# A change to a kernel

A Trainium2 kernel in raw Bass. Each change is traced through the code before it is run; then its result is given, and at the end why.

## The inputs

From the reference program:

~~~python
D_MODEL = 1024
BATCH = 1
SEQ = 256
DEPTH = 2
DEC_BATCH = 8
DEC_SEQ = 8
PAST_LEN = 2048
PAGE_SIZE = 128
BRANCH_W = D_MODEL
N_BRANCH = 3
D_FF = ((8 * D_MODEL // 3 + 127) // 128) * 128
CHUNK = 128
EPS = 1e-6
RET_HEADS = 8
RET_DK = BRANCH_W // RET_HEADS
RET_DV = BRANCH_W // RET_HEADS
RET_GN_EPS = 1e-5
ROPE_BASE = 10000.0
SSM_HEADDIM = 64
SSM_HEADS = BRANCH_W // SSM_HEADDIM
SSM_GROUPS = 2
SSM_STATE = 128
CONV_W = 4
CONV_DIM = BRANCH_W + 2 * SSM_GROUPS * SSM_STATE
RWKV_HEADDIM = 64
RWKV_HEADS = BRANCH_W // RWKV_HEADDIM
LORA_W = 64
LORA_A = 64
LORA_G = 128
RWKV_PROJ = 3 * BRANCH_W + LORA_W + LORA_A + LORA_G
RWKV_GN_EPS = 64e-5
N_MEM = 256
X_HEADS = 4
X_HEAD_DIM = D_MODEL // X_HEADS
RET_PROJ = 4 * BRANCH_W
SSM_PROJ = BRANCH_W + CONV_DIM + SSM_HEADS
GATE_PROJ = N_BRANCH * D_MODEL
PROJ = RET_PROJ + SSM_PROJ + RWKV_PROJ + GATE_PROJ
PROJ_SPLITS = [RET_PROJ, RET_PROJ + SSM_PROJ, RET_PROJ + SSM_PROJ + RWKV_PROJ]
~~~

The reference program's inputs, by name, type and shape:

~~~text
x_prompt: float32 [1, 256, 1024]
x_sample: float32 [8, 8, 1024]
mem_prompt: float32 [1, 256, 1024]
state_ret: float32 [2, 8, 8, 128, 128]
state_ssm: float32 [2, 8, 16, 64, 128]
state_conv: float32 [2, 8, 3, 1536]
state_rwkv: float32 [2, 8, 16, 64, 64]
state_shift: float32 [2, 8, 1, 3328]
cache_mem_k: float32 [2, 8, 256, 4, 256]
cache_mem_v: float32 [2, 8, 256, 4, 256]
ffa_norm: float32 [2, 1024]
ffa_w1: float32 [2, 1024, 2816]
ffa_w3: float32 [2, 1024, 2816]
ffa_w2: float32 [2, 2816, 1024]
mix_norm: float32 [2, 1024]
w_in: float32 [2, 1024, 13072]
ssm_conv_w: float32 [2, 4, 1536]
ssm_conv_b: float32 [2, 1536]
ssm_dt_bias: float32 [2, 16]
ssm_a_log: float32 [2, 16]
ssm_d: float32 [2, 16]
ssm_norm: float32 [2, 1024]
rwkv_mu: float32 [2, 3328]
rwkv_w0: float32 [2, 1024]
rwkv_w_w2: float32 [2, 64, 1024]
rwkv_a0: float32 [2, 1024]
rwkv_w_a2: float32 [2, 64, 1024]
rwkv_w_g2: float32 [2, 128, 1024]
rwkv_k_k: float32 [2, 1024]
rwkv_k_a: float32 [2, 1024]
rwkv_r_k: float32 [2, 16, 64]
rwkv_lnx_g: float32 [2, 1024]
rwkv_lnx_b: float32 [2, 1024]
w_branch: float32 [2, 3, 1024, 1024]
w_out: float32 [2, 1024, 1024]
xattn_norm: float32 [2, 1024]
mem_norm: float32 [2, 1024]
xattn_wq: float32 [2, 1024, 1024]
xattn_wk: float32 [2, 1024, 1024]
xattn_wv: float32 [2, 1024, 1024]
xattn_wo: float32 [2, 1024, 1024]
ffb_norm: float32 [2, 1024]
ffb_w1: float32 [2, 1024, 2816]
ffb_w3: float32 [2, 1024, 2816]
ffb_w2: float32 [2, 2816, 1024]
final_norm: float32 [1024]
~~~

## The kernel

This version passes the check below. Parts that the changes do not touch are left out, as marked.

~~~python
from contextlib import ExitStack, nullcontext
import math
import numpy as np
import concourse.bass as bass
from concourse import mybir
from concourse.alu_op_type import AluOpType as ALU
F32, F32R = mybir.dt.float32, mybir.dt.float32r
ACT = mybir.ActivationFunctionType
AX_X = mybir.AxisListType.X
P = 128
D = 1024
KT = D // P
L = 2
TP = 256
NS, SL = 8, 8
T = TP + NS * SL
DFF = 2816
FT = DFF // P
# ... lines 19 to 23 left out
CB = 12
# ... lines 25 to 44 left out
BASE = {}
# ... lines 46 to 62 left out
TOKQ = [0, 1, 8, 7]
# ... lines 64 to 67 left out
def constants():
# ... lines 69 to 74 left out
    pos = np.concatenate([np.arange(TP), np.tile(PAST + np.arange(SL), NS)]).astype(np.float32)
# ... lines 76 to 82 left out
    same = s // SL == t // SL
# ... lines 84 to 92 left out
    c["seqcol"] = two(np.arange(64)[:, None] // SL == np.arange(NS)[None, :])
    seqrow = (np.arange(NS)[:, None] == np.arange(64)[None, :] // SL)
    c["seqrow"] = np.tile(seqrow.reshape(1, -1), (P, 1))
    c["own4"] = i[:, None] % 32 // SL == np.arange(4)[None, :]
# ... lines 97 to 99 left out
    r[:TP:C64] = 0
    r[TP::SL] = 0
    c["reset64"] = np.tile(r, (P, 1))
    r = np.ones(T)
    r[:TP:P] = 0
    r[TP::SL] = 0
    c["reset128"] = np.tile(r, (P, 1))
    lg = np.log1p(-np.exp2(-5.0 - np.arange(8, dtype=np.float64)))
    c["kdec"] = np.exp((P - 1.0 - i)[:, None] * lg[None, :])
    c["s_kdec"] = np.exp((SL - 1.0 - i % SL)[:, None] * lg[None, :])
    c["sdec"] = np.tile(np.exp(P * lg), (P, 1))
    c["s_sdec"] = np.tile(np.exp(SL * lg), (P, 1))
    return c
def ret_constants():
# ... lines 114 to 119 left out
    ds = np.where((i >= j) & (i // SL == j // SL), np.exp(np.maximum(i - j, 0) * h), 0.0) * dk
# ... lines 121 to 147 left out
    def mark(self, ins, marks, name):
        value = marks.hit(name)
        ins.then_inc(marks.sem, 1)
        self.eng.wait_ge(marks.sem, value)
# ... lines 152 to 172 left out
def rwkv_steps(engine):
    out = []
    for c in range(NCH + 1):
        def add(name, eng):
            if eng == engine:
                out.extend((c, name, g) for g in GROUPS)
        if engine == "P":
            out.extend((c, name, g) for g in GROUPS for name in ("tokens", "products"))
        if engine == "V":
            out.extend((c, name, g) for g in GROUPS for name in ("lower", "masked"))
        add("tokens", "A")
        if c and engine == "A":
            out.extend((c - 1, "scaled", g) for g in GROUPS)
        for m in levels_of(c):
# ... lines 187 to 189 left out
            add(("x", m), "V")
            if c < NCH and engine == "P" and m in RHS_AT:
                out.extend((c, name, RHS_AT.index(m)) for name in ("cross", "rhs"))
        if c == NCH:
            add("read", "P")
            add("reads", "V")
            if engine == "P":
                out.extend((c, name, g) for g in GROUPS for name in ("cross", "rhs"))
        add("g", "A")
        add("solve", "P")
        add("sa", "A")
        add("out", "P")
        if c < NCH:
            add("y", "A")
        add("done", "V")
    if engine == "V":
        out += two_ahead("only", "updated", KT)
    if engine == "P":
# ... lines 208 to 214 stand in the diff
                    (tb, "read"), (tb, "y", 2), (tb, "y", 3)]
            out += [(tb, "update")] if tb < 2 else []
            out += [(tb, "yt")]
        if engine == "V":
            out += [(tb, "tr"), (tb, "xw")] + [(tb, "score", q) for q in range(4)] + [(tb, "y")]
            out += [(tb, "state"), (tb + 1, "cumd")] if tb < 2 else []
            out += [("only", 0), ("only", 1)] if tb == 2 else []
            out += [(tb, "yf")] + (["cm"] if tb == 1 else [])
        if engine == "A":
            out += [(tb, "exp", 0), (tb, "exp", 1), (tb, "tr"), (tb, "exp", 2), (tb, "exp", 3)]
    if engine == "P":
        out += [("update", 0), "sum"] + [("update", j) for j in range(1, 4)]
    if engine == "V":
        out += ["gate", ("updated", 0), ("updated", 1), ("only", 2), ("updated", 2), ("updated", 3), ("only", 3),
                "done"] + [("updated", t) for t in range(4, NS)]
    if engine == "A":
        out += ["z", "sq", "root"]
    return out
def ret_steps(engine):
    if engine == "A":
        return ["silu"] + [("tr", tb) for tb in range(3)]
    out = ["qd"] if engine == "V" else []
    out += [("tr", tb) for tb in range(3)]
    steps = [(tb, q) for tb in range(3) for q in range(2)]
    for m in range(6):
        out += [(*steps[m], "score")]
        out += [(*steps[m - 1], "out")] if 0 < m < 5 else []
        out += ["qm"] if m == 2 and engine == "V" else []
    out += [("only", 0), ("only", 1)] if engine == "V" else []
    out += [("read", 0), ("read", 1), (2, 0, "out"), (2, 1, "out")]
    for j in range(4):
        out += [("update", j)] + ([("only", j + 2)] if engine == "V" and j < 2 else [])
    return out
UNITS = [("p", t, hd) for t in range(2) for hd in range(NX)] + [("s", b, 0) for b in SAMPLES]
def att_steps(engine):
    n, four = len(UNITS), 2 * NX + 3
    out = {"P": [("v", 0), ("v", 1), ("s", 0), ("s", 1)], "V": [("max", 0), ("max", 1), ("p", 0), ("p", 1)],
           "A": [("v", 0), ("v", 1), ("exp", 0), ("exp", 1)]}[engine]
    for u in range(n + 1):
        if engine == "P":
            out += [s for s in (("t", u), ("s", u + 2), ("o", u - 1)) if 0 <= s[1] < n]
            out += [("turn", four)] if u == four + 2 else []
        if engine == "V":
# ... lines 258 to 262 left out
        if engine == "A":
            out += [("t", u)] if u < n else []
            out += [("exp", u + 2)] if u + 2 < n else []
    out += {"P": [("turn", n - 1)], "V": [("ot", n - 1), ("o", n - 1)], "A": []}[engine]
    return out
def build(nc, ins, outs):
    with ExitStack() as ctx:
        def sem(name):
            return ctx.enter_context(nc.semaphore(name))
# ... lines 272 to 286 left out
        gp = ctx.enter_context(nc.psum_tensor("gemm_banks", [P, RING, 512], F32))
        mp = ctx.enter_context(nc.psum_tensor("mixer_banks", [P, 4, 512], F32))
        def bank(k):
            return mp[:, k, :] if k < 4 else gp[:, k - 4, :]
# ... lines 291 to 293 left out
        def sum_spans():
            return [mp[:].rearrange("p a b -> p (a b)"), gp[:, 0, :]]
        class Region:
            def __init__(self, at=0, end=AW):
                self.at, self.end = at, end
            def __call__(self, *dims):
# ... lines 300 to 303 left out
                return split(v, *dims)
        def split(v, *dims):
            if len(dims) < 2:
                return v
            names = "abcdef"[:len(dims)]
            return v.rearrange(f"p ({' '.join(names)}) -> p {' '.join(names)}", **dict(zip(names, dims)))
        def K(name, lo=0, hi=P):
            a, n = CONST[name]
            return const[lo:hi, a:a + n]
        def PR(name, i=0, parts=P):
            a, _ = PF[name]
            if isinstance(i, int):
                return par[0:parts, a + i:a + i + 1]
            return par[0:parts, bass.ds(i + a, 1)]
        def rep(v, n):
            return v.unsqueeze(1).to_broadcast([v.shape[0], n, v.shape[1]])
        def head_rows(hh):
            return slice(64 * hh, 64 * hh + 64)
        def each(v, n):
            return v.unsqueeze(len(v.shape)).to_broadcast([*v.shape, n])
# ... lines 324 to 342 left out
        gates = [split(arena[:, gates_at + j * KT * T:gates_at + (j + 1) * KT * T], KT, T) for j in (1, 2, 0)]
# ... lines 344 to 362 left out
        S = split(flat(mixed)[:, 24 * T:24 * T + KT * C64], KT, C64)
# ... lines 364 to 376 left out
        XX, KR = R(2, 2, 4, C64), R(KT, 2, C64)
# ... lines 378 to 401 left out
        dts = R(10, T)
        rb = split(flat(dts)[:, 0:KT * T], KT, T)
        tok = R(3, 4, 16)
# ... lines 405 to 413 left out
        dg = R(NS + 2, 16)
# ... lines 415 to 417 left out
        cumd = split(spare[:, 0:16 * P], 16, P)
        edge, edge_part, new_s, new_p = (split(spare[:, a:a + n * CB], CB, *d) for a, n, d in (
            (16 * P, 24, (NS, 3)), (16 * P + 24 * CB, 16, (NS, 2)), (16 * P + 40 * CB, 24, (NS, 3)), (16 * P + 64 * CB, 3, (3,))))
        one_cum = dts[0:48, 4]
        R = Region(AW - KT * T - CB * (NS + 1) * 3, AW - KT * T)
        conv_s = R(CB, NS, 3)
# ... lines 424 to 440 left out
        chunk_done, psum_free = sem("chunk_done"), sem("psum_free")
        w_here = [sem(f"weights_here{s}") for s in range(RING)]
        weights_high, weights_split, high_used = sem("weights_high"), sem("weights_split"), sem("high_used")
        gated, own_act, own_dve = sem("gated"), sem("own_act"), sem("own_dve")
# ... lines 445 to 447 left out
        rw_saved = sem("rw_saved")
# ... lines 449 to 453 left out
        def arrived(eng, layer, name, count=None):
            s, whole = dma[name]
            eng.wait_ge(s, layer * whole + (whole if count is None else 16 * count))
            eng.sem_inc(waits_taken, 1)
# ... lines 458 to 476 left out
        rw = {e: marks(f"rwkv_{n}", rwkv_steps(e)) for e, n in (("P", "products"), ("V", "vector"), ("A", "copies"))}
# ... lines 478 to 484 left out
        ss = {e: marks(f"ssd_{n}", ssd_steps(e)) for e, n in (("P", "products"), ("V", "vector"), ("A", "scalar"))}
        rt = {e: marks(f"ret_{n}", ret_steps(e)) for e, n in (("P", "products"), ("V", "vector"), ("A", "scalar"))}
        gate_open = marks("gate_sigmoids", [0, 1, 2])
        at = {e: marks(f"att_{n}", att_steps(e)) for e, n in (("P", "products"), ("V", "vector"), ("A", "scalar"))}
        layer_sems = ([chunk_done, psum_free, weights_high, weights_split, high_used, gated, acts_high, acts_low, squared, own_act, own_dve] + w_here + [blocks_zeroed, rw_saved] + fill_stored
# ... lines 490 to 574 left out
        def _(pool):
# ... lines 576 to 578 left out
            def weights(i, unit, pos):
# ... lines 580 to 582 left out
                nc.gpsimd.tensor_tensor(w_low[:, slot], ring[:, pos % RING, 0:D], w_high[:, slot].bitcast(F32),
                                        ALU.subtract).then_inc(weights_split, 1)
# ... lines 585 to 590 left out
            with pool.Fori(0, L) as l:
# ... lines 592 to 602 left out
                pool.dma_start(conv_s, ins["conv"][l]).then_inc(dma["conv_here"][0], 16)
# ... lines 604 to 610 left out
                        pool.wait_ge(rw["V"].sem, rw["V"].value[(c, "done", g)])
                    for b in (2 * c, 2 * c + 1):
                        pool.dma_start(sample_state(b), ins["rwkv"][l, b]).then_inc(dma["rwkv_states_here"][0], 16)
                pool.wait_ge(rw["A"].sem, rw["A"].value[(NCH - 1, "scaled", GROUPS[-1])])
                n += save(outs["p_rwkv"][l], S)
                fill("fill_rwkv", PREP_FILLS + AHEAD, 19)
                pool.wait_ge(rw["V"].sem, rw["V"].value[("updated", KT - 1)])
# ... lines 618 to 622 left out
                pool.sem_inc(rw_saved, 1)
# ... lines 624 to 631 left out
                pool.wait_ge(cv_first.sem, cv_first.value[CB - 1])
# ... lines 633 to 637 left out
                pool.wait_ge(ss["V"].sem, ss["V"].value[(1, "state")])
                n += save(outs["p_ssm"][l], sst)
                for t, b in enumerate(IN_PAIRS):
                    if t == NS // 2:
                        pool.wait_ge(ss["V"].sem, ss["V"].value["done"])
                        pool.dma_start(outs["ssd"], rb).then_inc(dma["ssd_stored"][0], 16)
                    pool.wait_ge(ss["V"].sem, ss["V"].value[("updated", t)])
# ... lines 645 to 652 left out
                pool.wait_ge(rt["V"].sem, rt["V"].value[(1, 1, "out")])
# ... lines 654 to 663 left out
                    pool.wait_ge(rt["V"].sem, rt["V"].value[("update", j)])
# ... lines 665 to 687 left out
                pool.wait_ge(at["P"].sem, at["P"].value[("v", 1)])
# ... lines 689 to 694 left out
                    pool.wait_ge(at["P"].sem, at["P"].value[("s", 2 * NX + b - 6)])
                    load_k(b)
                for b in (5, 6, 7):
                    pool.wait_ge(at["P"].sem, at["P"].value[("o", 2 * NX + b - 5)])
# ... lines 699 to 706 left out
        def _(pe):
# ... lines 708 to 787 left out
            def second_ff(seg):
                b, g0 = BASE[seg], gate_base[seg]
                for c in range(FT):
                    pe.wait_ge(weights_high, RANK[b] + c + 1)
                    slot = (RANK[b] + c) % AHEAD
                    here = [(j, *divmod(c * KT + j, FT)) for j in range(KT)]
# ... lines 794 to 812 left out
            def need(m, name):
                pe.wait_ge(m.sem, m.value[name])
# ... lines 815 to 988 left out
            def ssd():
# ... lines 990 to 1006 left out
                def cum(tb, q):
# ... lines 1008 to 1013 left out
                    here = bank(4 + q % 2)[0:n, :].rearrange("p (a b) -> p a b", b=P)[:, :, 0:n]
# ... lines 1015 to 1256 left out
                for name, u in att_steps("P"):
# ... lines 1258 to 1262 left out
            mm(mp[:, 0, 0:T], K("ones"), nsq[:, 1], start=False, stop=True).then_inc(layer_sums, 1)
# ... lines 1264 to 1293 left out
        def _(act_):
            A_ = Engine(act_, own_act)
            f = nc.scalar.activation
            def need(m, name):
                act_.wait_ge(m.sem, m.value[name])
# ... lines 1299 to 1301 left out
            def weights(i, unit, pos):
                s, slot = pos % RING, RANK[pos] % AHEAD
                act_.wait_ge(w_here[s], i * (16 * unit // RING) + 16 * (pos // RING + 1))
                if RANK[pos] >= AHEAD:
                    act_.wait_ge(high_used, i * unit + (RANK[pos] - AHEAD + 1))
                f(w_high[:, slot], ring[:, s, 0:D], ACT.Copy).then_inc(weights_high, 1)
# ... lines 1308 to 1312 left out
            def high_parts(tag, src, full=None):
                if tag != "ffa":
                    act_.wait_ge(chunk_done, BASE[PAIRS[tag]])
# ... lines 1316 to 1320 left out
            def norm(tag):
                nc.scalar.preload_act_table_set("natural_log_exp_and_others")
                if tag == "ffa":
                    act_.wait_ge(layer_sums, layer + 1)
# ... lines 1325 to 1327 left out
            def square(seg, sq, i, evacuations):
                act_.wait_ge(psum_free, RING + BASE[seg] + evacuations)
# ... lines 1330 to 1334 left out
            def silus(seg):
                b, g0 = BASE[seg], gate_base[seg]
                def silu(i, c):
                    act_.wait_ge(chunk_done, i * RING + (b + c + 1))
# ... lines 1339 to 1341 left out
                    act_.wait_ge(psum_free, i * RING + (RING + b + c + 2))
                    f(act_high[:, i * 2 + c // 2, :], act[:, i * 2 + c // 2, :], ACT.Copy).then_inc(acts_high, 1)
# ... lines 1344 to 1349 left out
                act_.wait_ge(gated, g0 + FT)
# ... lines 1351 to 1360 left out
            def fill(seg, count):
                for c in range(filled[seg], filled[seg] + count):
                    i, pos = FILLS[seg] + c, BASE[seg] + c
                    act_.wait_ge(chunk_done, pos + 1)
                    if i >= STAGES:
                        act_.wait_ge(fill_stored[i % STAGES], 16 * (i // STAGES))
                    f(stage[:, i % STAGES], fill_bank(seg, c), ACT.Copy).then_inc(psum_free, 1)
                    weights(0, RING, pos + AHEAD)
                filled[seg] += count
            def rwkv_columns():
                b = BASE["rwkv"]
                nc.scalar.preload_act_table_set("sigmoid_and_others")
                def gates(i):
                    need(lora_mm, i)
                    A_(f(LW[:, i], bank(0)[:, 0:T], ACT.Sigmoid, bias=PR("w0", i)))
                    A_(f(Aa[:, i], bank(1)[:, 0:T], ACT.Sigmoid, bias=PR("a0", i)))
                    A_(f(rw_g[:, i], bank(2)[:, 0:T], ACT.Copy))
                    A_.mark(f(gain[:, i], Aa[:, i], ACT.Identity, bias=one_less[:, i:i + 1], scale=PR("k_a", i)), lora_act, i)
                def keys(i):
                    act_.wait_ge(psum_free, RING + b + 3 + i)
                    A_(f(Bt[:, i], kk_[:, i], ACT.Copy, scale=PR("k_k", i)))
                    square = f(E3[:, i], kk_[:, i], ACT.Square, scale=PR("k_k", i))
                    A_.mark(square, pre_a, ("squares", i // 4)) if i % 4 == 3 else A_(square)
                for c in range(RT):
                    if c == 2:
                        act_.wait_ge(psum_free, RING + b + 2)
# ... lines 1387 to 1393 left out
                    if c == 16:
                        nc.scalar.preload_act_table_set("exp_and_others")
                        need(pre_v, "c")
                        A_.mark(f(E, LW, ACT.Exp, scale=-math.exp(-0.5)), pre_a, "e")
                    if c == 17:
                        A_.mark(f(LW, LW, ACT.Exp, scale=math.exp(-0.5)), pre_a, "e3")
                        nc.scalar.preload_act_table_set("natural_log")
                    if c == 19:
                        need(pre_v, ("kkmax", 1))
                        A_(f(E3, E3, ACT.Ln, scale=float(1 << 20)))
                    if c == 20:
                        nc.scalar.preload_act_table_set("exp_and_others")
                        A_.mark(f(E3, E3, ACT.Exp, bias=K("eps")[:, 3:4], scale=-0.5), pre_a, "norms")
# ... lines 1407 to 1409 left out
            def gate_copy(c):
                act_.wait_ge(chunk_done, BASE["gates"] + c + 1)
                if c == 6:
                    need(rt["V"], ("only", 3))
                f(gates[0][:, c], gate_bank(c), ACT.Copy).then_inc(psum_free, 1)
            def rw_headnorm(sq, root, eps):
# ... lines 1416 to 1421 left out
                A_(f(r0_, b0, ACT.Ln, bias=eps, scale=1.0 / hsize["rw"]))
                A_(f(r1_, b1, ACT.Ln, bias=eps, scale=1.0 / hsize["rw"]))
                A_(f(b0, r0_, ACT.Exp, scale=-0.5))
                A_.mark(f(b1, r1_, ACT.Exp, scale=-0.5), hn_a, ("rw", "root"))
                fill("fill_rwkv", 3)
            def ret_headnorm(sq, root, eps):
# ... lines 1428 to 1438 left out
                A_(f(r1_, b1, ACT.Ln, bias=eps, scale=1.0 / hsize["ret"]))
                A_.mark(f(r0_, b0, ACT.Ln, bias=eps, scale=1.0 / hsize["ret"]), hn_a, ("ret", "logs"))
                A_.mark(f(root, root, ACT.Exp, scale=-0.5), hn_a, ("ret", "root"))
# ... lines 1442 to 1447 left out
            def rwkv():
                fill("fill_rwkv", PREP_FILLS - 4)
                need(pre_v, "done")
                act_.wait_ge(blocks_zeroed, 1)
                V, A, M = rw["V"], rw["A"], rw["P"]
                for c in range(NCH + 1):
# ... lines 1454 to 1458 left out
                    for g in GROUPS:
# ... lines 1460 to 1462 left out
                        f(Vc[:, gs], vt, ACT.Copy)
                        if c < NCH:
                            f(Ktok[:, gs], kt, ACT.Copy)
                            need(V, (c, "lower", g))
                            A_.mark(f(Btok[:, gs], bt, ACT.Copy, scale=-1.0), A, (c, "tokens", g))
                        else:
                            f(Ktokbd[0:64, gs, 64:128], kt[0:64], ACT.Copy)
                            f(Ktokbd[64:128, gs, 0:64], kt[64:128], ACT.Copy)
                            need(V, (c, "lower", g))
                            f(Btokbd[0:64, gs, 0:64], bt[0:64], ACT.Copy, scale=-1.0)
                            A_.mark(f(Btokbd[64:128, gs, 64:128], bt[64:128], ACT.Copy, scale=-1.0), A, (c, "tokens", g))
                    for g in GROUPS if c else ():
                        need(V, (c - 1, "done", g))
                        for p in range(4 * g, 4 * g + 4):
                            ins_ = f(S[:, p], S[:, p], ACT.Copy, scale=pend[:, p, c - 1:c])
                        A_.mark(ins_, A, (c - 1, "scaled", g))
                    for g in GROUPS:
                        need(M, (c, "rhs", g))
                        A_.mark(f(Gc[:, 4 * g:4 * g + 4], four(g, 0, 256), ACT.Copy), A, (c, "g", g))
                    for g in GROUPS:
                        need(M, (c, "solve", g))
                        A_.mark(f(SAc[:, 4 * g:4 * g + 4], four(g, 2, 0), ACT.Copy), A, (c, "sa", g))
                    for g in GROUPS if c < NCH else ():
                        need(M, (c, "out", g))
                        A_.mark(f(Bt[:, 4 * g:4 * g + 4, tc], four(g, 1, 256), ACT.Copy), A, (c, "y", g))
                rw_headnorm(E, E3, K("eps")[:, 2:3])
            def ssm_columns():
                V, A = ss["V"], ss["A"]
                b = BASE["ssm"]
                silus_at = {4: (0,), 5: (1, 2), 6: (3,), **{c: (c - 2,) for c in range(7, 13)}, 13: (11,)}
                silus_at[6] = (3, 4)
                silus_at[7] = (5,)
# ... lines 1495 to 1500 stand in the diff
                        need(cv_v, i)
                        A_.mark(f(xc[:, i], filtered[:, i % 4], ACT.Silu), cv_a, i)
                for c in range(1 + CB):
                    if AHEAD <= c < 1 + CB - AHEAD:
                        weights(0, RING, b + c + AHEAD)
# ... lines 1506 to 1512 stand in the diff
                            act_.wait_ge(cv_a.sem, cv_a.value[i - 4])
                        A_(f(new_p[:, i], here[:, TP - 3:TP], ACT.Copy))
                        A_(f(new_s[:, i], in_samples(here)[:, :, SL - 3:SL], ACT.Copy))
                        A_.mark(f(filtered[:, i % 4], here[:, 0:T], ACT.Identity, bias=PR("conv_b", i), scale=PR("conv_w", 3 * CB + i)),
# ... lines 1517 to 1530 stand in the diff
                act_.wait_ge(psum_free, evacuated["ssm"])
                silus(1 + CB)
                nc.scalar.preload_act_table_set("exp_and_others")
            def ssd():
                V, A, M = ss["V"], ss["A"], ss["P"]
                need(cv_v, CB - 1)
                A_.mark(f(cumd[32:48], each(K("ident", 32, 48)[:, 32:48], P), ACT.Copy, scale=-1.0), A, "negated")
                fill("fill_ssd", 1)
                for tb, (c0, n) in enumerate(TBS):
                    fill("fill_ssd", 1)
                    for q in range(4):
                        if q == 2:
                            need(V, (tb, "tr"))
                            A_.mark(f(btok[0:n], bank(2)[0:n, 0:2 * P].rearrange("p (a b) -> p a b", b=P), ACT.Copy), A, (tb, "tr"))
                        need(M, (tb, "cum", q))
                        if q >= 2:
                            need(V, (tb, "score", q - 2))
                        here, s = bank(4 + q % 2)[0:n, :].rearrange("p (a b) -> p a b", b=P)[:, :, 0:n], seg[0:n, q % 2, :, 0:n]
                        A_(f(s, here, ACT.Relu, scale=-1.0))
                        A_.mark(f(s, s, ACT.Exp, scale=-1.0), A, (tb, "exp", q))
                        if q % 2:
                            fill("fill_ssd", 1)
                    if tb == 2:
                        arrived(act_, layer, "z_back")
# ... lines 1555 to 1562 left out
            def retention():
                V, A, M = rt["V"], rt["A"], rt["P"]
                arrived(act_, layer, "vg_back")
                act_.wait_ge(psum_free, evacuated["ret"])
                A_.mark(f(qkvg[:, 24:32], qkvg[:, 24:32], ACT.Silu), A, "silu")
                for tb, (c0, n) in enumerate(TBS):
                    need(M, ("tr", tb))
                    A_(f(vtk[0:n, tb, 0:512], bank(6)[0:n, 0:512], ACT.Copy))
                    A_.mark(f(vtk[0:n, tb, 512:1024], bank(7)[0:n, 0:512], ACT.Copy), A, ("tr", tb))
# ... lines 1572 to 1574 left out
            def attention():
                V, A, M = at["V"], at["A"], at["P"]
                for name, u in att_steps("A"):
                    if name == "v":
                        need(M, ("v", u))
                        A_(f(vtok[:, u, 0:512], bank(0)[:, 0:512], ACT.Copy))
                        A_.mark(f(vtok[:, u, 512:1024], bank(1)[:, 0:512], ACT.Copy), A, ("v", u))
                    if name == "exp":
# ... lines 1583 to 1585 left out
                        A_.mark(f(prob[:, u % 2], bank(u % 2)[:, 0:NMEM], ACT.Exp, bias=amax[:, u:u + 1], scale=XSCALE,
                                  accum_out=asum[:, u:u + 1]), A, ("exp", u))
                    if name == "t":
# ... lines 1589 to 1591 left out
                        A_.mark(f(probT[:, u % 2], bank(2 + u % 2)[:, 0:2 * P].rearrange("p (a b) -> p a b", b=P), ACT.Copy),
                                A, ("t", u))
            act_.wait_ge(x_here, 32)
            for part in PARTS:
                f(nsq[:, 2 * part:2 * part + 2], x[:, 2 * part:2 * part + 2], ACT.Square).then_inc(first_squares, 1)
            with act_.Fori(0, L) as layer:
# ... lines 1598 to 1614 left out
                arrived(act_, layer, "ssd_back")
                high_parts("ssd", rb_back)
                arrived(act_, layer, "gates_back")
# ... lines 1618 to 1620 left out
                arrived(act_, layer, "mem_here")
# ... lines 1622 to 1624 left out
                act_.wait_ge(psum_free, evacuated["rwkv_out"])
                high_parts("out", merged)
                need(n_sum, "mem")
                rsqrt(mroot, mp[:, 1, 0:NMEM], minv, n_root, "mem")
# ... lines 1629 to 1632 left out
                rsqrt(xroot, mp[:, 0, 0:T], xinv, n_root, "xattn")
# ... lines 1634 to 1639 left out
                arrived(act_, layer, "stored", SAVES)
# ... lines 1641 to 1644 left out
                act_.wait_ge(psum_free, evacuated["ffb2"])
                layer_end(act_, layer)
                A_.n = 0
            act_.wait_ge(layer_sums, L + 1)
            f(nroot, mp[:, 0, 0:T], ACT.Ln, bias=K("eps")[:, 0:1], scale=1.0 / D).then_inc(final_root, 1)
            act_.wait_ge(final_root, 1)
            f(ninv, nroot, ACT.Exp, scale=-0.5).then_inc(final_inv, 1)
        @block.vector
        def _(dve):
            V_ = Engine(dve, own_dve)
            tt, ts, stt = nc.vector.tensor_tensor, nc.vector.tensor_scalar, nc.vector.scalar_tensor_tensor
            copy = nc.vector.tensor_copy
            def need(m, name):
                dve.wait_ge(m.sem, m.value[name])
            def scale_all(dst, src, gain, inv, marked=None, m=None):
                for k in range(KT):
                    ins_ = stt(dst[:, k, :], src[:, k, :], PR(gain, k), inv, ALU.mult, ALU.mult)
# ... lines 1662 to 1666 left out
            def weights(i, unit, pos):
# ... lines 1668 to 1670 left out
                tt(w_low[:, slot], ring[:, pos % RING, 0:D], w_high[:, slot].bitcast(F32), ALU.subtract).then_inc(weights_split, 1)
# ... lines 1672 to 1702 left out
            def gated_product(seg):
                b, g0 = BASE[seg], gate_base[seg]
                def product(i, c):
# ... lines 1706 to 1713 left out
                    tt(act_low[:, i * 2 + c // 2, :], a, act_high[:, i * 2 + c // 2, :].bitcast(F32), ALU.subtract).then_inc(acts_low, 1)
# ... lines 1715 to 1793 left out
            def prepare_rwkv(c):
                (b0, b1), (r0_, r1_), (v0, v1) = sum_spans(), spans(rr), spans(vv)
                if c in (16, 18):
                    half = (c - 16) // 2
                    need(pre_p, ("kkss", half))
                    V_.mark(ts(E3[:, 4 * half:4 * half + 4], mp[:, 0:4, 0:T], 1e-24, None, ALU.max), pre_v, ("kkmax", half))
# ... lines 1800 to 1811 left out
                if c == 22:
                    for i in range(KT):
                        ins_ = stt(E3[:, i], rr[:, i], PR("r_k", i), kk_[:, i], ALU.mult, ALU.mult)
                        V_(ins_) if i < KT - 1 else V_.mark(ins_, pre_v, "rk")
                if c == 23:
                    ar0, kkc, ec = AR[:, :, 0:NCH, 0], chunks64(Bt[:, :, 0:TP]), chunks64(E[:, :, 0:TP])
                    V_(tt(ar0[:, :, :, 1:C64], kkc[:, :, :, 1:C64], ec[:, :, :, 0:C64 - 1], ALU.mult))
                    V_(copy(ar0[:, :, :, 0], kkc[:, :, :, 0]))
                    V_(copy(pend, ec[:, :, :, C64 - 1]))
                if c == 24:
                    ar0 = AR[:, :, NCH, 0].rearrange("p a (b t) -> p a b t", t=SL)
                    kkc, ec = (v[:, :, TP:T].rearrange("p a (b t) -> p a b t", t=SL) for v in (Bt, E))
                    V_(tt(ar0[:, :, :, 1:SL], kkc[:, :, :, 1:SL], ec[:, :, :, 0:SL - 1], ALU.mult))
                    V_(copy(ar0[:, :, :, 0], kkc[:, :, :, 0]))
                    V_(copy(pends, ec[:, :, :, SL - 1]))
                    V_(tt(kk_, kk_, LW, ALU.mult))
                if c == RT - 1:
# ... lines 1829 to 1832 left out
                    arrived(dve, layer, "x_stored")
                    arrived(dve, layer, "shift_stored")
            def strided(v, *dims, skip=0):
                return bass.AP(tensor=v.tensor, offset=v.offset + skip, ap=[list(v.ap[0])] + [list(d) for d in dims])
            def halves(name):
                return split(K(name), 2, C64).unsqueeze(1).to_broadcast([P, 4, 2, C64])
            def rwkv():
                V, A, M = rw["V"], rw["A"], rw["P"]
                V_.mark(nc.vector.memset(S, 0.0), pre_v, "done")
                for i in range(KT):
                    V_(stt(rr[:, i], rr[:, i], PR("lnx_b", i), rw_g[:, i], ALU.add, ALU.mult))
                for i in range(KT):
                    V_(ts(rw_g[:, i], rw_g[:, i], PR("lnx_g", i), None, ALU.mult))
                V_(nc.vector.memset(Ys, 0.0))
                dve.wait_ge(blocks_zeroed, 1)
                for c in range(NCH + 1):
# ... lines 1849 to 1853 left out
                    def start_l(g):
                        need(M, (c, "tokens", g))
                        V_(tt(Lc[:, 4 * g:4 * g + 4], bv(g, 2, 0), rep(K(pre + "lo"), 4), ALU.mult))
                        V_.mark(tt(XX[:, g, 1], bv(g, 2, 0), rep(K("nm0t"), 4), ALU.mult), V, (c, "lower", g))
                    def start_x(g):
                        need(M, (c, "products", g))
                        xr = strided(XX[:, g, 0, 0], (C64, 4), (RBc[:, 4 * g].offset - XX[:, g, 0, 0].offset, 2), (1, C64))
                        V_(tt(xr, split(bank(4 * g)[:, 0:512], 4, 2, C64), halves(pre + "xr"), ALU.mult))
                        x8 = XX[:, g].rearrange("p a b c -> p (a b) c")
                        V_.mark(tt(x8, x8, rep(K("ident2"), 8), ALU.add), V, (c, "masked", g))
                    def mask_kr(g):
                        V_(tt(KR[:, 4 * g:4 * g + 4], split(bank(4 * g + 1)[:, 0:512], 4, 2, C64), halves(pre + "kr"), ALU.mult))
# ... lines 1866 to 1871 left out
                    def x(m, g):
# ... lines 1873 to 1875 left out
                        old, more = (strided(v, *parts, skip=b) for v in (XX[:, g, 0, 0], bank(4 * g + 2)))
                        V_.mark(tt(old, old, more, ALU.add), V, (c, ("x", m), g))
# ... lines 1878 to 1887 left out
                    if c == NCH:
                        for g in GROUPS:
                            need(M, (c, "read", g))
                            rd = bv(g, 2, 0, 128)
                            V_(copy(GSc[:, 4 * g:4 * g + 4], rd[:, :, 0:64]))
                            V_.mark(copy(YS[:, 4 * g:4 * g + 4], rd[:, :, 64:128]), V, (c, "reads", g))
# ... lines 1894 to 1900 left out
                def only(p):
                    if p >= 2:
                        need(M, ("update", p - 2))
                    V_(tt(Vx[:, p % 2], rep(Vc[:, p], NS), each(K("seqcol"), C64), ALU.mult))
                    V_.mark(tt(SAx[:, p % 2], rep(SAc[:, p], NS), each(K("seqcol"), C64), ALU.mult), V, ("only", p))
# ... lines 1906 to 1909 left out
                for p in range(KT):
# ... lines 1911 to 1913 left out
                    V_.mark(tt(sp_, sp_, each(pends[:, p], C64), ALU.mult), V, ("updated", p))
                    if p + 2 < KT:
                        only(p + 2)
                need(hn_a, ("rw", "sq"))
                V_(tt(LW, Bt, rw_g, ALU.mult))
                need(hn_a, ("rw", "root"))
                (b0, b1), (v0, v1) = sum_spans(), spans(LW)
                V_.mark(tt(v1, b1, v1, ALU.mult), hn_v, ("rw", "tail"))
                V_(tt(v0, b0, v0, ALU.mult))
                V_.mark(tt(rc, LW, rr, ALU.add), hn_v, ("rw", "done"))
            def convolve(i):
                need(cv_first, i)
                here, d, w = gp[:, (BASE["ssm"] + 1 + i) % RING], filtered[:, i % 4], lambda s: PR("conv_w", (3 - s) * CB + i)
                here_s, d_s = in_samples(here), in_samples(d)
                V_(stt(d_s[:, :, 0:3], here_s[:, :, 0:3], w(0), edge[:, i], ALU.mult, ALU.add))
                for s in (1, 2, 3):
                    V_(stt(d_s[:, :, s:SL], here_s[:, :, 0:SL - s], w(s), d_s[:, :, s:SL], ALU.mult, ALU.add))
                for s in (1, 2):
                    V_(stt(d[:, s:TP], here[:, 0:TP - s], w(s), d[:, s:TP], ALU.mult, ALU.add))
                V_.mark(stt(d[:, 3:TP], here[:, 0:TP - 3], w(3), d[:, 3:TP], ALU.mult, ALU.add), cv_v, i)
# ... lines 1934 to 1985 stand in the diff
                V, A, M = ss["V"], ss["A"], ss["P"]
                D_ = lambda k: dts[0:16, k]
                id16 = K("ident", 0, 16)[:, 0:16]
                def spread(tb):
                    c0, n = TBS[tb]
                    if tb:
                        need(M, (tb - 1, "cum", 3))
                    V_.mark(tt(cumd[0:16, :, 0:n], rep(D_(0)[:, c0:c0 + n], 16), each(id16, n), ALU.mult), V, (tb, "cumd"))
                def only(j):
                    if j >= 2:
                        need(M, ("update", j - 2))
                    V_.mark(ts(bm[0:64, j % 2], btok[0:64], K("own4", 0, 64)[:, j:j + 1], None, ALU.mult), V, ("only", j))
                def decayed(t):
                    s3 = split(ssS[:, IN_PAIRS[t]], 16, C64)
                    V_(tt(s3, s3, each(elast[:, 2 + IN_PAIRS[t]], C64), ALU.mult))
                def updated(t):
                    need(M, ("update", t // 2))
                    s2 = split(ssS[:, IN_PAIRS[t]], 2, 512)
                    added = (gp[:, 0:2, :], mp[:, 0:2, :], mp[:, 2:4, :])[t % 3]
                    V_.mark(tt(s2, s2, added, ALU.add), V, ("updated", t))
                need(M, "tok")
                V_(copy(tok[:, 0:2, 1:4], bank(0)[:, 0:128].rearrange("p (a b c) -> p a b c", b=4, c=16)[:, :, 1:4]))
                V_(copy(tok[0:64, 2, 1:4], bank(0)[0:64, 128:192].rearrange("p (b c) -> p b c", c=16)[:, 1:4]))
                V_.mark(copy(elast, bank(1)[:, 0:(NS + 2) * 16].rearrange("p (a b) -> p a b", b=16)), V, "tok")
                spread(0)
                V_(nc.vector.memset(sst, 0.0))
                for tb, (c0, n) in enumerate(TBS):
                    need(M, (tb, "tr"))
                    heads8 = lambda v: v.rearrange("p (a b) -> p a b", b=C64)
                    for g in range(2):
                        V_(tt(heads8(xdt[0:n, g * 512:(g + 1) * 512]), heads8(bank(g)[0:n, 0:512]),
                              each(tok[0:n, tb, 1, 8 * g:8 * g + 8], C64), ALU.mult))
                    V_.mark(tt(cbm[0:n, :, 0:n], bank(2)[0:n, 2 * P:4 * P].rearrange("p (a b) -> p a b", b=P)[:, :, 0:n],
                               rep(K("ssdmask", 0, n) if tb < 2 else K("s_ssdmask", 0, 64), 2), ALU.mult), V, (tb, "tr"))
                    for g in range(2):
                        ins_ = tt(heads8(xw[0:n, g * 512:(g + 1) * 512]), heads8(bank(g)[0:n, 0:512]),
                                  each(tok[0:n, tb, 3, 8 * g:8 * g + 8], C64), ALU.mult)
                        V_(ins_) if g == 0 else V_.mark(ins_, V, (tb, "xw"))
                    for q in range(4):
# ... lines 2025 to 2027 left out
                        V_.mark(tt(sco[0:n, q % 2, :, 0:n], seg[0:n, q % 2, :, 0:n], rep(cbm[0:n, q // 2, 0:n], 4), ALU.mult),
                                V, (tb, "score", q))
                    y3 = split(ytok, 16, C64)[0:n]
                    need(M, (tb, "read"))
                    for g in range(2):
                        V_(tt(y3[:, 8 * g:8 * g + 8], heads8(bank(g)[0:n, 0:512]), each(tok[0:n, tb, 2, 8 * g:8 * g + 8], C64),
# ... lines 2034 to 2039 left out
                    if tb < 2:
                        need(M, (tb, "update"))
                        s3 = split(sst, 16, C64)
                        V_(tt(s3, s3, each(elast[:, tb], C64), ALU.mult))
                        V_.mark(tt(split(sst, 2, 512), split(sst, 2, 512), gp[:, 0:2, :], ALU.add), V, (tb, "state"))
# ... lines 2045 to 2050 left out
                    for k in range(8):
                        xk = xc[:, k, c0:c0 + n]
                        ins_ = stt(xk, xk, PR("ssm_d", k), bank((3, 6)[k // 4])[:, (k % 4) * P:(k % 4) * P + n], ALU.mult, ALU.add)
                        V_(ins_) if k < 7 else V_.mark(ins_, V, (tb, "yf"))
                    if tb == 1:
                        for g in range(2):
                            ins_ = tt(Cm[:, g], rep(xc[:, 10 + g, TP:T], NS), split(K("seqrow"), NS, C64), ALU.mult)
# ... lines 2058 to 2074 left out
            def retention():
                V, A, M = rt["V"], rt["A"], rt["P"]
                arrived(dve, layer, "rettab_here")
                V_(tt(qd[:, :, 0:P], qkvg[:, 0:8, P:TP], qtab, ALU.mult))
                for b in SAMPLES:
                    ins_ = tt(qd[:, :, P + b * SL:P + (b + 1) * SL], qkvg[:, 0:8, TP + b * SL:TP + (b + 1) * SL],
                              qtab[:, :, 0:SL], ALU.mult)
                    V_(ins_) if b < NS - 1 else V_.mark(ins_, V, "qd")
                for tb, (c0, n) in enumerate(TBS):
                    need(M, ("tr", tb))
                    kd = K("kdec" if tb < 2 else "s_kdec", 0, n)
                    for g in range(2):
                        ins_ = tt(split(ktok[:, tb], 8, P)[0:n, 4 * g:4 * g + 4],
                                  bank(4 + g)[0:n, :].rearrange("p (a b) -> p a b", b=P), each(kd[:, 4 * g:4 * g + 4], P), ALU.mult)
# ... lines 2089 to 2099 left out
                def out(m):
# ... lines 2101 to 2104 left out
                    o = copy(ra[:, hs, c0:c0 + n], bank(2 + m % 2)[:, 0:4 * n].rearrange("p (a b) -> p a b", b=n))
# ... lines 2106 to 2110 left out
                    if tb == 0:
                        V_.mark(copy(Sp[:, hs], st), V, (tb, q, "out"))
                    else:
                        V_(tt(Sp[:, hs], Sp[:, hs], each(K("sdec")[:, hs], P), ALU.mult))
                        V_.mark(tt(Sp[:, hs], Sp[:, hs], st, ALU.add), V, (tb, q, "out"))
                def masked_queries():
                    for j in range(4):
                        qm = (qm01, qm23)[j // 2][:, j % 2].rearrange("p a (b t) -> p a b t", t=SL)
# ... lines 2119 to 2182 left out
                for name, u in att_steps("V"):
# ... lines 2184 to 2349 left out
~~~

## The check

Each version is built for the chip and then run in the instruction-level simulator with its race detector on. The run must end, and the outputs must be finite and agree with the reference within bounds. A version can fail by a data race, a semaphore race, a deadlock, NaN or inf, wrong values, a read of memory that it has not written, or a refusal by the build. The simulator fills memory that was never written with NaN and refuses most reads of bytes that still belong to an earlier tile. The race detector takes semaphore waits and drains, with what follows from them, as order. Queue order serves between TensorE's matmuls and transposes, except in the row-tile case below; on another engine it does not order a compute instruction's write after an earlier compute instruction's read, whatever the distance. It also counts as data races, when nothing orders them, two engines on one PSUM bank and 32-partition quadrant, reads included; two matmuls from different row tiles of one tiling mode into one bank and quadrant; and two Pool instructions in which different Q7 cores both read or both write the same 16 partitions, the cores being counted from each operand's start partition. A wait on an engine's compute instruction covers its earlier compute instructions. Most reads of SBUF or PSUM bytes last written under another tensor's name are refused, padding included.

## Change 1, to the kernel above

~~~diff
--- before.py
+++ after.py
@@ -208,7 +208,7 @@
         out += [("update", p) for p in range(KT)]
     return out
 def ssd_steps(engine):
-    out = {"P": ["tok"], "V": ["x", "u", "dt", "small", "tok", (0, "cumd")], "A": ["e", "ln", "exps", "negated"]}[engine]
+    out = {"P": ["tok"], "V": ["edges", "x", "u", "dt", "small", "tok", (0, "cumd")], "A": ["edges", "e", "ln", "exps", "negated"]}[engine]
     for tb in range(3):
         if engine == "P":
             out += [(tb, "tr"), (tb, "cum", 0), (tb, "cum", 1), (tb, "y", 0), (tb, "cum", 2), (tb, "y", 1), (tb, "cum", 3),
@@ -1495,6 +1495,8 @@
                 for c in range(AHEAD):
                     weights(0, RING, b + AHEAD + c)
                 need(hn_v, ("rw", "done"))
+                arrived(act_, layer, "conv_here")
+                A_.mark(f(mp[:, 0, 0:CB * NS * 3], conv_s.rearrange("p a b c -> p (a b c)"), ACT.Copy), ss["A"], "edges")
                 act_.wait_ge(rw_saved, 1)
                 def silus(c):
                     for i in silus_at.get(c, ()):
@@ -1506,7 +1508,7 @@
                     act_.wait_ge(chunk_done, b + c + 1)
                     here = gp[:, (b + c) % RING]
                     if c == 0:
-                        f(dts[0:16, 1], here[0:16, 0:T], ACT.Identity, bias=PR("dt_bias", 0, 16)).then_inc(psum_free, 1)
+                        f(mp[0:16, 0, 0:T], here[0:16, 0:T], ACT.Identity, bias=PR("dt_bias", 0, 16)).then_inc(psum_free, 1)
                     else:
                         i = c - 1
                         if i >= 4:
@@ -1517,14 +1519,15 @@
                                 cv_first, i)
                     if c == 1:
                         need(V, "x")
-                        f(dts[0:16, 4], dts[0:16, 3], ACT.Exp, scale=-1.0)
+                        f(mp[0:16, 1, 0:T], mp[0:16, 2, 0:T], ACT.Exp, scale=-1.0)
                         A_.mark(f(dts[0:16, 9, 0:1], PR("a_log", 0, 16), ACT.Exp), A, "e")
                     if c == 2:
                         need(V, "u")
-                        A_.mark(f(dts[0:16, 6], dts[0:16, 5], ACT.Ln), A, "ln")
+                        A_.mark(f(dts[0:16, 6], mp[0:16, 2, 0:T], ACT.Ln), A, "ln")
                     if c == 6:
                         need(V, "dt")
-                        f(dts[0:16, TOKQ[3]], dts[0:16, TOKQ[3]], ACT.Exp)
+                        f(mp[0:16, 2, 0:T], dts[0:16, TOKQ[3]], ACT.Exp)
+                        f(mp[0:16, 3, 0:T], dts[0:16, TOKQ[0]], ACT.Exp)
                         A_.mark(f(dts[0:16, TOKQ[2]], dts[0:16, TOKQ[0]], ACT.Exp), A, "exps")
                     silus(c)
                 first_weights("fill_ssd")
@@ -1934,52 +1937,56 @@
                 dve.sem_inc(psum_free, 1)
             def edges():
                 w = lambda j, n: each(each(par[:, PF["conv_w"][0] + j * CB:PF["conv_w"][0] + (j + 1) * CB], NS), n)
-                V_(tt(edge, conv_s, w(0, 3), ALU.mult))
-                V_(tt(edge_part, conv_s[:, :, :, 1:3], w(1, 2), ALU.mult))
-                V_(tt(edge[:, :, :, 0:2], edge[:, :, :, 0:2], edge_part, ALU.add))
-                V_(tt(edge_part[:, :, :, 0:1], conv_s[:, :, :, 2:3], w(2, 1), ALU.mult))
-                V_(tt(edge[:, :, :, 0:1], edge[:, :, :, 0:1], edge_part[:, :, :, 0:1], ALU.add))
+                old, acc = (split(mp[:, k, 0:CB * NS * 3], CB, NS, 3) for k in (0, 1))
+                need(ss["A"], "edges")
+                dve.wait_ge(rw_saved, 1)
+                V_(tt(acc, old, w(0, 3), ALU.mult))
+                V_(tt(edge_part, old[:, :, :, 1:3], w(1, 2), ALU.mult))
+                V_(tt(acc[:, :, :, 0:2], acc[:, :, :, 0:2], edge_part, ALU.add))
+                V_(tt(edge_part[:, :, :, 0:1], old[:, :, :, 2:3], w(2, 1), ALU.mult))
+                V_(tt(acc[:, :, :, 0:1], acc[:, :, :, 0:1], edge_part[:, :, :, 0:1], ALU.add))
                 bias = par[:, PF["conv_b"][0]:PF["conv_b"][0] + CB]
-                V_(tt(edge, edge, each(each(bias, NS), 3), ALU.add))
+                V_.mark(tt(edge, acc, each(each(bias, NS), 3), ALU.add), ss["V"], "edges")
+                V_(nc.vector.memset(one_cum, 0.0))
+                V_(nc.vector.memset(one_cum[0:16], 1.0))
             def ssm_columns():
                 V, A = ss["V"], ss["A"]
                 D_ = lambda k: dts[0:16, k]
                 V_.restart()
-                arrived(dve, layer, "conv_here")
-                dve.wait_ge(rw_saved, 1)
                 edges()
                 dve.wait_ge(psum_free, RING + BASE["ssm"] + 1)
-                V_(ts(D_(2), D_(1), 0.0, None, ALU.max))
-                V_(ts(D_(3), D_(1), -1.0, None, ALU.mult))
-                V_.mark(tt(D_(3), D_(3), D_(1), ALU.max), V, "x")
+                x_, u_, v_, w_ = (mp[0:16, k, 0:T] for k in range(4))
+                V_(ts(D_(2), x_, 0.0, None, ALU.max))
+                V_(ts(D_(3), x_, -1.0, None, ALU.mult))
+                V_.mark(tt(v_, D_(3), x_, ALU.max), V, "x")
                 convolve(0)
                 need(A, "e")
-                V_.mark(ts(D_(5), D_(4), 1.0, None, ALU.add), V, "u")
+                V_.mark(ts(v_, u_, 1.0, None, ALU.add), V, "u")
                 convolve(1)
                 need(A, "ln")
-                V_(ts(D_(5), D_(5), 1.0, 1e-30, ALU.subtract, ALU.add))
-                V_(nc.vector.reciprocal(D_(5), D_(5)))
-                V_(stt(D_(6), D_(6), 1e-30, D_(5), ALU.add, ALU.mult))
-                V_(tt(D_(6), D_(6), D_(4), ALU.mult))
+                V_(ts(v_, v_, 1.0, 1e-30, ALU.subtract, ALU.add))
+                V_(nc.vector.reciprocal(v_, v_))
+                V_(stt(D_(6), D_(6), 1e-30, v_, ALU.add, ALU.mult))
+                V_(tt(v_, D_(6), u_, ALU.mult))
                 convolve(2)
-                V_(tt(D_(1), D_(6), D_(2), ALU.add))
-                V_(ts(D_(2), D_(1), dts[0:16, 9, 0:1], -1.0, ALU.mult, ALU.mult))
-                V_(nc.vector.tensor_tensor_scan(D_(0), K("reset128", 0, 16), D_(2), 0.0, ALU.mult, ALU.add))
-                cp, lp = (D_(k)[:, 0:TP].rearrange("p (c t) -> p c t", t=P) for k in (0, 7))
-                cs, ls = (D_(k)[:, TP:T].rearrange("p (c t) -> p c t", t=SL) for k in (0, 7))
-                V_(tt(lp, each(cp[:, :, P - 1], P), cp, ALU.subtract))
-                V_.mark(tt(ls, each(cs[:, :, SL - 1], SL), cs, ALU.subtract), V, "dt")
-                V_(nc.vector.memset(one_cum, 0.0))
-                V_(nc.vector.memset(one_cum[0:16], 1.0))
-                V_(copy(one_cum[32:48], D_(0)))
+                V_(tt(x_, D_(2), v_, ALU.add))
+                V_(copy(D_(1), x_))
+                V_(ts(w_, x_, dts[0:16, 9, 0:1], -1.0, ALU.mult, ALU.mult))
+                V_(nc.vector.tensor_tensor_scan(u_, K("reset128", 0, 16), w_, 0.0, ALU.mult, ALU.add))
+                V_(copy(D_(0), u_))
+                up, cp, lp = (v[:, 0:TP].rearrange("p (c t) -> p c t", t=P) for v in (u_, D_(0), D_(7)))
+                us, cs, ls = (v[:, TP:T].rearrange("p (c t) -> p c t", t=SL) for v in (u_, D_(0), D_(7)))
+                V_(tt(lp, each(up[:, :, P - 1], P), cp, ALU.subtract))
+                V_.mark(tt(ls, each(us[:, :, SL - 1], SL), cs, ALU.subtract), V, "dt")
+                V_(copy(one_cum[32:48], u_))
                 convolve(3)
                 convolve(4)
                 convolve(5)
                 need(A, "exps")
-                V_(tt(D_(7), D_(7), D_(1), ALU.mult))
+                V_(tt(D_(7), v_, D_(1), ALU.mult))
                 id16 = K("ident", 0, 16)[:, 0:16]
-                V_(tt(dg[0:16, 0:2], each(D_(8)[:, P - 1:TP:P], 16), rep(id16, 2), ALU.mult))
-                V_.mark(tt(dg[0:16, 2:], each(D_(8)[:, TP + SL - 1:T:SL], 16), rep(id16, NS), ALU.mult), V, "small")
+                V_(tt(dg[0:16, 0:2], each(w_[:, P - 1:TP:P], 16), rep(id16, 2), ALU.mult))
+                V_.mark(tt(dg[0:16, 2:], each(w_[:, TP + SL - 1:T:SL], 16), rep(id16, NS), ALU.mult), V, "small")
                 for i in range(6, CB):
                     convolve(i)
             def ssd():
~~~

### Trace

1. Hunks in order.
 - `ssd_steps`: "edges" becomes the first step of both "V" and "A".
 - ACT `ssm_columns`, head: it waits for `conv_here`, copies `conv_s` into `mp[:, 0, 0:288]` (12·8·3 = 288 fp32) and marks "edges".
 - ACT loop: c==0 writes `mp[0:16, 0, 0:T]` instead of `dts[0:16, 1]`. c==1 reads mp bank 2 and writes bank 1. c==2 reads bank 2. c==6 writes banks 2 and 3.
 - DVE `edges`: it reads bank 0 (`old`), accumulates in bank 1 (`acc`), writes `edge` and marks "edges". The two `one_cum` memsets move here.
 - DVE `ssm_columns`: the waits on `conv_here` and `rw_saved` leave (`rw_saved` moves into `edges`). The dt chain uses x_, u_, v_, w_ = mp banks 0 to 3, partitions 0 to 15.

2. Mark order. On "A" the issue order is edges, e, ln, exps, negated, which is the list's order. On "V" it is edges, x, u, dt, small, then tok in `ssd`, again the list's order. Values therefore agree with hits.

3. Is mp bank 0 free when ACT copies into it? The copy stands after `need(hn_v, ("rw", "done"))`. The last DVE reads of the banks in `rwkv` are `tt(v1, b1, ...)` and `tt(v0, b0, v0)`, both issued before the instruction marked "done". A wait on an engine's compute instruction covers its earlier compute instructions, and ACT's own earlier headnorm writes of b0 and b1 were read there. For the shown accesses, that `need` closes the question. Whether PE touches mp inside the ssm columns stands in lines left out, so no claim is made.

4. Operand legality. T = 256 + 64 = 320 fp32 fits one 512-word bank, as does 288. All the mp tiles are F32, so VectorE and ScalarE writes are 4-byte ones. The PSUM page of the Trainium skill allows at most one tensor input of a VectorE instruction from PSUM. Going down the list:
 - `tt(acc, old, w)` has one.
 - `tt(acc.., acc.., edge_part)` has one.
 - `tt(v_, D_(3), x_)` has one.
 - `stt(D_(6), D_(6), 1e-30, v_)` has one.
 - `tt(x_, D_(2), v_)` has one; that is why `D_(2)` stays in SBUF.
 - The scan takes `reset128` from SBUF and `w_`.
 - `tt(lp, each(up..), cp)` has one, because `cp` is the SBUF copy.
 - The two `dg` products read only `w_` from PSUM.

 None has two.

5. Edges handoff, forward direction. ACT: `A_.mark(f(mp[:, 0, 0:CB * NS * 3], conv_s...), ss["A"], "edges")`. DVE: `need(ss["A"], "edges")` before `tt(acc, old, w(0, 3))`. The writer is ordered before the reader. `conv_s` itself is covered by `arrived(act_, layer, "conv_here")`, and DVE no longer reads it.

6. Edges handoff, reverse direction: what keeps ACT from overwriting bank 0 while DVE still reads `old`? After the copy, ACT runs `act_.wait_ge(rw_saved, 1)`, defines `silus`, and enters the loop. For c = 0:
 - `if AHEAD <= c` is false for any positive AHEAD, and a `weights` call would only wait on `w_here` and `high_used` anyway.
 - Next comes `act_.wait_ge(chunk_done, b + c + 1)`, that is b + 1.
 - Then `f(mp[0:16, 0, 0:T], here[0:16, 0:T], ACT.Identity, ...)`.

 The numbered gaps show nothing hidden here: lines 1501 to 1505 are printed, and the hunk continues at 1506 with the `chunk_done` wait, then `here`, then the write.

 On the other side, DVE reads bank 0 in three instructions: `tt(acc, old, w(0, 3))`, `tt(edge_part, old[:, :, :, 1:3], ...)` and `tt(edge_part[:, :, :, 0:1], old[:, :, :, 2:3], ...)`. All cover 128 partitions, so partitions 0 to 15 and words 0 to 287 overlap ACT's write of words 0 to 319.

7. Could `chunk_done >= b + 1` imply that these reads are over? `chunk_done` counts product chunks in the gp ring. The first ssm chunk needs its weights and a free gp bank. DVE's contributions on the printed lines are weight splits and `psum_free` increments; `edges` raises neither, and its only increment for others is the "edges" mark on `ss["V"].sem`. The last DVE act printed before `edges` is `dve.sem_inc(psum_free, 1)`, which precedes the bank 0 reads in the queue and says nothing about them. PE can thus have finished chunk b while DVE waits for "edges" or for `rw_saved`.

 Does `rw_saved` help? Pool raises it, and ACT and DVE both wait for it. It releases both at the same moment rather than ordering one after the other.

8. Who waits for V's "edges"? `V_.mark(tt(edge, acc, ...), ss["V"], "edges")` makes DVE wait on itself. ACT's first wait on `ss["V"]` is `need(V, "x")`, at c == 1, after the c == 0 write. At c = 0, `silus(0)` is empty, as `silus_at` starts at 4. Nothing orders the write after the reads. It is an unordered write after read, and also two engines on bank 0, quadrant 0. The PSUM page says such a pairing is not arbitrated and raises a collision. If the write did land early, `old` in rows 0 to 15 would become dt values.

 In the version before, the c == 0 write went to `dts[0:16, 1]`, while `edges` touched `conv_s`, `edge` and `edge_part`, so that write needed no such wait.

9. The remaining exchanges.
 - c==0 to DVE: `dve.wait_ge(psum_free, RING + BASE["ssm"] + 1)` orders the read of `x_`.
 - ACT's c==1 write of bank 1 follows `need(V, "x")`, which covers DVE's `acc` reads.
 - While ACT reads bank 2 at c==1, DVE is in `convolve(0)` on gp, then waits for "e".
 - While ACT runs Ln on bank 2, DVE is in `convolve(1)`, then waits for "ln".
 - After "dt", ACT writes banks 2 and 3 while DVE's `copy(one_cum[32:48], u_)` reads bank 1. The banks differ.
 - DVE reads `v_` and `w_` only after `need(A, "exps")`.

 The values also follow: `w_` = exp of D_(0), formerly read as `D_(8)`, with TOKQ[2] = 8 and TOKQ[3] = 7.

10. Moved memsets of `one_cum` (dts slot 4). They now come before the dt chain, but slot 4 is no longer ACT's scratch: c==1 writes mp bank 1 instead. They stand after `dve.wait_ge(rw_saved, 1)`, and rows 32 to 47 get `u_` later in DVE's queue under its own waits.

11. Weighing. The one fault found is ACT's c == 0 write of mp bank 0 against DVE's `edges` reads of that bank, with no wait on V's "edges". The lack of order does not depend on timing, so the race detector should see it in the first layer. Wrong convolution edges would be a later consequence. The forecast is a data race.

Verdict before the run: it fails with a data race (chance of passing: 4 in 100).

### Result

The version failed with a data race.

~~~text
PsumBankConflict: PSUM bank conflict (core 0): DVE READ(mixer_banks) and the earlier Activation WRITE(mixer_banks) both use PSUM bank 4, partitions 0-31, and nothing orders them: the earlier instruction is Activation instruction #359 and engine DVE is only synchronized with Activation instructions through #358.
Prior Instruction I-11067 : ACT Activation wait:S[chunk_done]>=117 out=[dt.float32@mixer_banks_set:[[2048, 16], [1, 320]]] in=[dt.float32@gemm_banks_set:[[2048, 16], [1, 320]], dt.float32@par_set+206:[[208, 16], [1, 1]], 1, 0] func=ActivationFunctionType.Identity  update:S[psum_free]++1
Current Instruction I-13408 : DVE TensorTensor wait:S[rw_saved]>=1 out=[dt.float32@mixer_banks_set+512:[[2048, 128], [1, 288]]] in=[dt.float32@mixer_banks_set:[[2048, 128], [1, 288]], dt.float32@par_set+48:[[208, 128], [1, 12], [0, 8], [0, 3]]] op=AluOpType.mult  update:S[own_dve]++1
~~~

## Trying a fix

Steps 6 to 8 already found this fault. Activation #359, waiting only on `chunk_done>=117`, writes 320 words of mixer bank 0, reported as bank 4. The DVE `TensorTensor` is `tt(acc, old, w(0, 3))`, reading 288 words there. The missing ACT wait is on V's "edges".

~~~diff
--- before.py
+++ after.py
@@ -1509,4 +1509,5 @@
                     here = gp[:, (b + c) % RING]
                     if c == 0:
+                        need(V, "edges")
                         f(mp[0:16, 0, 0:T], here[0:16, 0:T], ACT.Identity, bias=PR("dt_bias", 0, 16)).then_inc(psum_free, 1)
                     else:
~~~

V's "edges" mark follows all three reads of `old`, so the c == 0 write comes after them. No cycle shows: DVE needs only A's "edges", already issued, and `rw_saved`, for which ACT has already waited. No count changes. The later bank exchanges are covered by "x", "e", "ln", "dt" and "exps". The remaining risk is a fault the first one hid, likely in left-out PE uses of the mixer banks; a pass is expected. Chance of passing: 88 in 100.

The patched version passed the check.

The run confirms that a wait on V's "edges" before the c == 0 write suffices for the check; the patched version was not run on a chip. This cures the fault and keeps the whole change. It gives up the overlap of that write with `edges`, and waits past the last read of `old` to the bias add. The forecast's PE risk was a guess at left-out lines. The try's list of waits for the later bank exchanges leaves out two: V's "u", before the Ln reads bank 2, and the `psum_free` wait, before DVE reads `x_`.

## Why change 1 failed

The deciding rule is in the PSUM page: accesses by two engines to one bank and quadrant must be ordered, reads included. Before the change ACT wrote `dts[0:16, 1]` here, which `edges` did not read. On a chip, an overlap in time raises `PSUM_COLLISION`, mostly with wrong data for the reader, and an early write corrupts the edges (not run).

The trace in hindsight. The forecast was right. Steps 6 to 8 decided it. The message shows the write ahead of the first bank 0 read, the case step 8 put as "If the write did land early".

Step 7 is wrong where it says "The last DVE act printed before `edges` is `dve.sem_inc(psum_free, 1)`, which precedes the bank 0 reads in the queue". By the line numbers that line (1934) is the last of `convolve`, which `ssm_columns` calls only after `edges()`, so within a layer it follows the bank 0 reads; the printed line before `edges()` there is `V_.restart()`. The finding does not need it.

Step 9's "DVE reads `v_` and `w_` only after `need(A, "exps")`" holds only for the reads that follow "dt": before it, `tt(x_, D_(2), v_, ALU.add)` reads `v_` and the scan reads `w_`.

Step 3 left PE's use of `mp` open; the patched version uses the same four banks at the same places, and the check found no conflict there.

To carry over. When scratch moves into a PSUM bank, check that any two accesses by different engines to one bank and quadrant are ordered, directly or through other waits: not only the read after the write, but also the next write after the last read. A semaphore that a third engine raises and both wait for does not by itself order one against the other.
